# A change to a kernel

A Trainium2 kernel in Tile. Each change is traced through the code before it is run; then its result is given, and at the end why.

## The inputs

From the reference program:

~~~python
D_MODEL = 1024
BATCH = 1
SEQ = 512
DEPTH = 1
PLE_DIM = 256
D_FF = 4 * D_MODEL
EPS = 1e-6
RET_HEADS = 4
RET_DK = 128
RET_DV = 256
RET_CHUNK = 128
RET_QK = RET_HEADS * RET_DK
RET_V = RET_HEADS * RET_DV
ATT_PATTERNS = ((128, 1), (512, 4), (2048, 16))
N_GROUPS = len(ATT_PATTERNS)
ATT_HEADS = 4
ATT_HD = 128
ATT_W = ATT_HEADS * ATT_HD
ROPE_THETA = 10000.0
N_BRANCH = 2
IN_SIZES = (RET_QK, RET_QK, RET_V, RET_V,
            N_GROUPS * ATT_W, N_GROUPS * ATT_W, N_GROUPS * ATT_W,
            N_BRANCH * D_MODEL)
D_IN = int(sum(IN_SIZES))
IN_OFFSETS = tuple(int(o) for o in np.cumsum(IN_SIZES)[:-1])
kernel_name = "hybrid_gated_retention_dilated_attn_block"
_drawn_inputs = setup_inputs
def setup_inputs(seed: int = 0) -> dict:
    key = jax.random.key(seed)
    ks = jax.random.split(key, 20)
    f32 = jnp.float32
    def nrm(k, shape, scale):
        return jax.random.normal(k, shape, f32) * scale
    def gain(k, shape):
        return 1.0 + 0.02 * jax.random.normal(k, shape, f32)
    return {
        "x": nrm(ks[0], (BATCH, SEQ, D_MODEL), 1.0),
        "p": nrm(ks[1], (DEPTH, BATCH, SEQ, PLE_DIM), 1.0),
        "w_in": nrm(ks[2], (DEPTH, D_MODEL, D_IN), D_MODEL ** -0.5),
        "b_gate": nrm(ks[3], (DEPTH, N_BRANCH * D_MODEL), 0.01),
        "g_mix": gain(ks[4], (DEPTH, D_MODEL)),
        "q_gain": gain(ks[5], (DEPTH, N_GROUPS, ATT_HD)),
        "k_gain": gain(ks[6], (DEPTH, N_GROUPS, ATT_HD)),
        "ret_gn": gain(ks[7], (DEPTH, RET_V)),
        "w_ret_out": nrm(ks[8], (DEPTH, RET_V, D_MODEL), RET_V ** -0.5),
        "w_att_out": nrm(ks[9], (DEPTH, ATT_W, D_MODEL), ATT_W ** -0.5),
        "w_o": nrm(ks[10], (DEPTH, D_MODEL, D_MODEL), D_MODEL ** -0.5),
        "g_mlp": gain(ks[11], (DEPTH, D_MODEL)),
        "w_up": nrm(ks[12], (DEPTH, D_MODEL, D_FF), D_MODEL ** -0.5),
        "w_down": nrm(ks[13], (DEPTH, D_FF, D_MODEL), D_FF ** -0.5),
        "g_ple": gain(ks[14], (DEPTH, D_MODEL)),
        "w_ple_proj": nrm(ks[15], (DEPTH, PLE_DIM, D_MODEL), PLE_DIM ** -0.5),
        "w_ple_gate": nrm(ks[16], (DEPTH, D_MODEL, D_MODEL), D_MODEL ** -0.5),
    }
def setup_inputs(seed=0):
    import zlib
    import numpy as np
    out = dict(_drawn_inputs(seed))
    spreads = {}
    factors = {'b_gate': 28.29,
     'g_mix': 4.202,
     'q_gain': 39.781,
     'k_gain': 39.525,
     'ret_gn': 21.755,
     'g_mlp': 12.223,
     'g_ple': 200.0,
     'p': 8.0,
     'w_ple_proj': 8.0,
     'w_ple_gate': 8.0}
    for name, (base, spread) in spreads.items():
        noise = np.random.default_rng([zlib.crc32(name.encode()), seed]).standard_normal(out[name].shape)
        drawn = base * np.exp(spread * noise) if base else spread * noise
        out[name] = __import__('jax').numpy.asarray(drawn.astype(out[name].dtype))
    for name, factor in factors.items():
        out[name] = (out[name] * factor).astype(out[name].dtype)
    return out
~~~

## The kernel

This version passes the check below.

~~~python
from contextlib import ExitStack
import numpy as np
import concourse.bacc as bacc
import concourse.bass as bass
import concourse.tile as tile
from concourse import mybir
from concourse.bass_utils import run_bass_kernel_spmd
from concourse.masks import make_identity
F32 = mybir.dt.float32
F32R = mybir.dt.float32r
AF = mybir.ActivationFunctionType
ALU = mybir.AluOpType
AX = mybir.AxisListType
P = 128
S = 512
D = 1024
NT = S // P
KD = D // P
DFF = 4 * D
NF = DFF // 512
H = 4
HD = 128
NG = 3
DIL = 4
EPS = 1e-6
SCALE = HD ** -0.5
NEG = -3.0e38
WARM = 12
RQ, RK, RV, RG = 0, 512, 1024, 2048
AQ, AK, AV = 3072, 4608, 6144
GR, GA = 7680, 8704
def shape_constants():
    f = np.float32
    pos = np.arange(S, dtype=f)
    lin = np.arange(64, dtype=f) * f(1 / 63)
    ret = (1 / (10000.0 ** lin.astype(np.float64)).astype(f)).astype(f)
    rope = np.power(10000.0, (-np.arange(0, HD, 2, dtype=f) / f(HD)).astype(np.float64)).astype(f)
    cst = np.zeros((2, S, 2, HD), f)
    for n, fr in enumerate((rope, ret)):
        ang = (pos[:, None] * fr[None]).astype(np.float64)
        c, s = np.cos(ang).astype(f), np.sin(ang).astype(f)
        cst[n, :, 0] = np.concatenate([c, c], 1)
        cst[n, :, 1] = np.concatenate([-s, s], 1)
    i, j = np.arange(P)[:, None], np.arange(P)[None]
    mask = np.full((P, 4 * P), NEG, f)
    mask[:, 0:P][j >= i] = 0.0
    mask[:, P : 2 * P][j <= i] = 0.0
    mask[:, 2 * P : 3 * P][j <= i] = 0.0
    mask[:, 3 * P :][(j <= i) & ((i - j) % 4 == 0)] = 0.0
    log_g = np.log1p(-np.exp2(-5.0 - np.arange(H, dtype=np.float64)))
    d = np.arange(S)[None] - np.arange(P)[:, None]
    dec = np.exp(log_g[:, None, None] * np.maximum(d, 0)[None]) * (HD ** -0.5)
    dec = np.where(d[None] >= 0, dec, 0.0).astype(f)
    return {"c_rot": cst.reshape(2 * S, 2 * HD), "c_mask": mask, "c_dec": dec}
def R(ap):
    return ap.bitcast(F32R)
class Block:
    def __init__(self, ctx, tc, a):
        self.tc, self.nc, self.a = tc, tc.nc, a
        pool = lambda n, b, **k: ctx.enter_context(tc.tile_pool(name=n, bufs=b, **k))
        self.const = pool("const", 1)
        self.wraw = pool("wraw", 3)
        self.wsp = pool("wsp", 4)
        self.bigp = pool("bigp", 16)
        self.tmpp = pool("tmpp", 12)
        self.tabp = pool("tabp", 4)
        self.sm = pool("sm", 8)
        self.psg = pool("psg", 4, space=bass.MemoryType.PSUM)
        self.psa = pool("psa", 4, space=bass.MemoryType.PSUM)
        self.dram = pool("dram", 1, space=bass.MemoryType.DRAM)
        self.n = 0
        self.ev = 0
        self.clock = 0
        self.queue = []
        self.done = set()
        self.plan, self.raws, self.loaded, self.used = [], [], [], 0
    def later(self, lag, fn, key=None):
        self.queue.append((self.clock + lag, fn, key))
    def pop(self, i):
        _, fn, key = self.queue.pop(i)
        fn()
        if key is not None:
            self.done.add(key)
    def tick(self):
        self.clock += 1
        for i, (ready, _, _) in enumerate(self.queue):
            if ready <= self.clock:
                self.pop(i)
                return
    def force(self, key):
        while key not in self.done:
            self.pop(0)
    def nm(self, s):
        self.n += 1
        return f"{s}{self.n}"
    def big(self, s="b"):
        return self.bigp.tile([P, 4, 512], F32, tag="big", name=self.nm(s))
    def tmp(self, s="t"):
        return self.tmpp.tile([P, 512], F32, tag="tmp", name=self.nm(s))
    def small(self, w, s="s"):
        return self.sm.tile([P, w], F32, tag=f"sm{w}", name=self.nm(s))
    def bank(self, s="pa"):
        return self.psa.tile([P, 512], F32, tag="psa", name=self.nm(s))
    def gbank(self, s="pg"):
        return self.psg.tile([P, 512], F32, tag="psg", name=self.nm(s))
    def evac(self, out, in_):
        self.ev ^= 1
        if self.ev:
            self.nc.scalar.activation(out, in_, AF.Copy)
        else:
            self.nc.vector.tensor_copy(out, in_)
    AHEAD = 2
    def plan_rows(self, w, c0, nk, r0=0):
        for u in range(nk // 2):
            self.plan.append((w[r0 + 256 * u : r0 + 256 * (u + 1), c0 : c0 + 512], 2 * u if w is self.w_in else None))
    def plan_cols(self, w, c0, nk):
        for u in range(nk // 4):
            self.plan.append((w[512 * u : 512 * (u + 1), c0 : c0 + 256], 4 * u if w is self.w_in else None))
    def fetch(self, n):
        while len(self.raws) < min(len(self.plan), n):
            src, g0 = self.plan[len(self.raws)]
            raw = self.wraw.tile([P, 1024], F32, tag="raw", name=self.nm("raw"))
            k = src.shape[0] // P
            raw = raw.rearrange("p (k n) -> p k n", k=k)
            self.nc.sync.dma_start(raw, src.rearrange("(k p) n -> p k n", p=P))
            self.raws.append((raw, g0))
    def ahead(self, n):
        while len(self.loaded) < min(len(self.plan), self.used + n):
            self.fetch(len(self.loaded) + 1)
            self.loaded.append(self.split_unit(*self.raws[len(self.loaded)]))
    def units(self, n):
        self.ahead(n + (self.AHEAD if self.used else 0))
        out = self.loaded[self.used : self.used + n]
        self.used += n
        return out
    def split_unit(self, raw, g0):
        nc = self.nc
        k = raw.shape[1]
        hi = self.wsp.tile([P, 1024], F32, tag="whi", name=self.nm("whi")).rearrange("p (k n) -> p k n", k=k)
        lo = self.wsp.tile([P, 1024], F32, tag="wlo", name=self.nm("wlo")).rearrange("p (k n) -> p k n", k=k)
        if g0 is None:
            nc.scalar.activation(R(hi), raw, AF.Copy)
            nc.vector.tensor_tensor(R(lo), raw, hi, op=ALU.subtract)
        else:
            for i in range(k):
                g = self.gcol[:, g0 + i : g0 + i + 1]
                nc.scalar.activation(R(hi[:, i]), raw[:, i], AF.Copy, scale=g)
                nc.vector.scalar_tensor_tensor(R(lo[:, i]), raw[:, i], g, hi[:, i], op0=ALU.mult, op1=ALU.subtract)
        return R(hi), R(lo)
    def mm3(self, ps, sh, sl, mh, ml, first, last):
        t = self.nc.tensor
        t.matmul(ps, sh, mh, start=first, stop=False)
        t.matmul(ps, sh, ml, start=False, stop=False)
        t.matmul(ps, sl, mh, start=False, stop=last)
    def rows_gemm(self, act, nk, consume, perm=False, group=2, need=None, wave=None):
        banks = [None] * NT
        nu = nk // 2
        if wave is not None:
            us = []
            def part(t, u):
                if u == 0:
                    banks[t] = self.gbank()
                wh, wl = us[u]
                for k in range(2):
                    kk = 2 * u + k
                    sh, sl = self.stat(act, kk, t, perm)
                    self.mm3(banks[t], sh, sl, wh[:, k], wl[:, k], kk == 0, kk == nk - 1)
                if u == nu - 1:
                    consume(t, banks[t])
            for m in range(NT):
                with ExitStack() as st:
                    pass
                    wave(m)
                    us += self.units(1)
                    if m < NT - 1:
                        for t in range(m):
                            part(t, m)
                    self.force(("h", m, 1))
                    if m < NT - 1:
                        for u in range(m + 1):
                            part(m, u)
            for t in range(NT - 1):
                part(t, NT - 1)
            for u in range(nu):
                part(NT - 1, u)
            return
        for u0 in range(0, nu, group):
            us = self.units(min(group, nu - u0))
            for t in range(NT):
                if need is not None:
                    need(t)
                if u0 == 0:
                    banks[t] = self.gbank()
                for u, (wh, wl) in enumerate(us):
                    for k in range(2):
                        kk = 2 * (u0 + u) + k
                        sh, sl = self.stat(act, kk, t, perm)
                        self.mm3(banks[t], sh, sl, wh[:, k], wl[:, k], kk == 0, kk == nk - 1)
                    if u0 + u < nu - 1:
                        self.tick()
                if u0 + len(us) == nu:
                    consume(t, banks[t])
                    self.tick()
    def stat(self, act, k, t, perm):
        out = []
        for part in act:
            c = part[k // 4][:, k % 4]
            out.append(R(c.rearrange("p (l r) -> p r l", r=DIL)[:, t] if perm else c[:, t * P : (t + 1) * P]))
        return out
    def cols_gemm(self, act, nk, consume):
        banks = [self.gbank(), self.gbank()]
        nu = nk // 4
        us = self.units(nu)
        for n in range(2):
            for u, (wh, wl) in enumerate(us):
                for k in range(4):
                    kk = 4 * u + k
                    c = slice(n * P, (n + 1) * P)
                    self.mm3(banks[n], wh[:, k, c], wl[:, k, c],
                             R(act[0][kk // 4][:, kk % 4]), R(act[1][kk // 4][:, kk % 4]),
                             kk == 0, kk == nk - 1)
                    if kk == nk - 1:
                        consume(n, banks[n])
                    if k % 2:
                        self.tick()
    def rstd(self, ss, w, count):
        v, r = self.small(w, "v"), self.small(w, "r")
        self.nc.vector.tensor_scalar(v, ss, 1.0 / count, EPS, op0=ALU.mult, op1=ALU.add)
        self.nc.gpsimd.tensor_tensor(r, v, self.mhalf[:, :w], op=ALU.pow)
        return r
    def split_T(self, src, t, gcol, c, dst):
        nc = self.nc
        for part in src:
            n = part.shape[1] // P
            ps = self.bank("pt")
            for k in range(n):
                nc.tensor.transpose(ps[:, k * P : (k + 1) * P], part[:, k * P : (k + 1) * P], self.ident)
            for k in range(n):
                if gcol is None:
                    break
                i, o = ps[:, k * P : (k + 1) * P], slice(t * P, (t + 1) * P)
                kk = c + k
                g = gcol(kk)
                hi, lo = dst[0][kk // 4][:, kk % 4, o], dst[1][kk // 4][:, kk % 4, o]
                nc.scalar.activation(R(hi), i, AF.Copy, scale=g)
                nc.vector.scalar_tensor_tensor(R(lo), i, g, hi, op0=ALU.mult, op1=ALU.subtract)
            if gcol is None:
                pv = ps.rearrange("p (k t) -> p k t", k=4)
                hi, lo = (d[c // 4][:, :, t * P : (t + 1) * P] for d in dst)
                nc.scalar.activation(R(hi), pv, AF.Copy)
                nc.vector.tensor_tensor(R(lo), pv, hi, op=ALU.subtract)
            c += n
    def norm_T(self, x, t, goff, dst, key, lag):
        nc = self.nc
        ss = self.small(2, "ss")
        for h in range(2):
            j = self.tmp("j")
            nc.scalar.activation(j, x[:, h * 512 : (h + 1) * 512], AF.Square, accum_out=ss[:, h : h + 1])
        s1 = self.small(1, "s1")
        nc.vector.tensor_tensor(s1, ss[:, 0:1], ss[:, 1:2], op=ALU.add)
        r = self.rstd(s1, 1, D)
        for h in range(2):
            y = self.tmp("y")
            nc.vector.tensor_scalar(y, x[:, h * 512 : (h + 1) * 512], r, None, op0=ALU.mult)
            gain = None if goff is None else lambda k: self.gcol[:, goff + k : goff + k + 1]
            self.later(lag, lambda y=y, h=h: self.split_T([y], t, gain, 4 * h, dst), (key, t, h))
    def new_act(self, nbig, s):
        return ([self.big(s + "h") for _ in range(nbig)], [self.big(s + "l") for _ in range(nbig)])
    def setup(self):
        nc, a = self.nc, self.a
        rows = self.const.tile([48, P], F32, name="rows")
        names = ("g_mix", "ret_gn", "g_mlp", "g_ple", "b_gate")
        def row_loads(ns):
            for n in ns:
                o, k = 8 * names.index(n), a[n].shape[1] // P
                nc.sync.dma_start(rows[o : o + k], a[n][0].rearrange("(k p) -> k p", p=P))
        row_loads(names[:1])
        self.x_tiles = []
        xb = [self.big("x") for _ in range(2)]
        for t in range(NT):
            v = xb[t // 2].rearrange("p (t c) n -> p t (c n)", t=2)[:, t % 2]
            for h in range(2):
                c = slice(h * 512, (h + 1) * 512)
                nc.sync.dma_start(v[:, c], a["x"][0, t * P : (t + 1) * P, c])
            self.fetch(min(t + 1, 3))
            self.x_tiles.append(v)
        self.ident = self.const.tile([P, P], F32, name="ident")
        make_identity(nc, self.ident)
        warm = self.tmp("warm")
        nc.vector.memset(warm, 0.0)
        wb, wps = warm.bitcast(mybir.dt.bfloat16), self.bank("warm")
        for _ in range(WARM):
            nc.tensor.matmul(wps, wb[:, :P], wb[:, :512], start=True, stop=True)
        self.mhalf = self.const.tile([P, H], F32, name="mhalf")
        nc.gpsimd.memset(self.mhalf, -0.5)
        self.gcol = self.const.tile([P, 48], F32, name="gcol")
        def turn(lo, hi):
            ps = self.bank()
            nc.tensor.transpose(ps[:, lo:hi], rows[lo:hi], self.ident[lo:hi, lo:hi])
            nc.vector.tensor_copy(self.gcol[:, lo:hi], ps[:, lo:hi])
        turn(0, 8)
        row_loads(names[1:])
        self.turn_rows = lambda: turn(0, 48)
        self.rot_c = self.big("rotc")
        rc = self.rot_c.rearrange("p (s u) (v e) -> p s (u v) e", s=2, v=2)
        for s in range(2):
            nc.sync.dma_start(rc[:, s], a["c_rot"][s * S : (s + 1) * S].rearrange("(t p) e -> p t e", p=P))
        self.rc = rc
        mg = self.big("mg")
        self.mask = mg[:, 0]
        nc.sync.dma_start(self.mask, a["c_mask"])
        gv = mg.rearrange("p a b -> p (a b)")[:, 512:].rearrange("p (n w) -> p n w", n=4)
        for n, name in enumerate(("q_gain", "k_gain")):
            g = a[name][0]
            nc.sync.dma_start(gv[:, 2 * n], bass.AP(tensor=g.tensor, offset=g.offset, ap=[[0, P], [1, NG * HD]]))
            for half in range(2):
                nc.sync.dma_start(
                    gv[:, 2 * n + 1].rearrange("p (g e) -> p g e", g=NG)[:, :, half * 64 : half * 64 + 64],
                    bass.AP(tensor=g.tensor, offset=g.offset + 64 * (1 - half), ap=[[0, P], [HD, NG], [1, 64]]))
        self.gains = gv
    def rotate(self, zn, C, Sn):
        nc = self.nc
        t1, t2, o = self.tmp("ro"), self.tmp("ro"), self.tmp("ro")
        v4 = lambda ap: ap.rearrange("p (h e) -> p h e", h=H)
        bc = lambda ap, w: ap.unsqueeze(1).to_broadcast([P, H, w])
        nc.gpsimd.tensor_tensor(v4(t1), v4(zn), bc(C, HD), op=ALU.mult)
        for half in range(2):
            o0, i0 = half * 64, 64 - half * 64
            nc.vector.tensor_tensor(v4(t2)[:, :, o0 : o0 + 64], v4(zn)[:, :, i0 : i0 + 64],
                                    bc(Sn[:, o0 : o0 + 64], 64), op=ALU.mult)
        nc.vector.tensor_tensor(o, t1, t2, op=ALU.add)
        return o
    def heads_T(self, rots, perm, lag):
        out = self.big("hT")
        def head(h):
            ps = self.bank("ph")
            for t in range(NT):
                self.nc.tensor.transpose(ps[:, t * P : (t + 1) * P], rots[t][:, h * HD : (h + 1) * HD], self.ident)
            if perm:
                self.evac(out[:, h].rearrange("p (r l) -> p r l", r=DIL), ps.rearrange("p (l r) -> p r l", r=DIL))
            else:
                self.evac(out[:, h], ps)
        for h in range(H):
            self.later(lag, lambda h=h: head(h))
        return out
    def tables(self, g, n):
        C = self.tabp.tile([P, NT, HD], F32, tag="tab", name=self.nm("C"))
        Sn = self.tabp.tile([P, NT, HD], F32, tag="tab", name=self.nm("S"))
        for o, part, gi in ((C, 0, 2 * n), (Sn, 1, 2 * n + 1)):
            self.nc.gpsimd.tensor_tensor(
                o, self.rc[:, 0, :, part * HD : (part + 1) * HD],
                self.gains[:, gi, g * HD : (g + 1) * HD].unsqueeze(1).to_broadcast([P, NT, HD]), op=ALU.mult)
        return C, Sn
    def att_proj(self, g, n, **kw):
        nc = self.nc
        C, Sn = self.tables(g, n)
        rots = []
        def consume(t, ps):
            ss = self.small(H, "ss")
            j = self.tmp("j")
            for h in range(H):
                c = slice(h * HD, (h + 1) * HD)
                nc.scalar.activation(j[:, c], ps[:, c], AF.Square, accum_out=ss[:, h : h + 1])
            r = self.rstd(ss, H, HD)
            zn = self.tmp("zn")
            nc.vector.tensor_tensor(zn.rearrange("p (h e) -> p h e", h=H), ps.rearrange("p (h e) -> p h e", h=H),
                                    r.unsqueeze(2).to_broadcast([P, H, HD]), op=ALU.mult)
            rots.append(self.rotate(zn, C[:, t], Sn[:, t]))
        self.rows_gemm(self.hT, KD, consume, **kw)
        return self.heads_T(rots, g > 0, 8)
    def v_proj(self, perm):
        v = self.big("v")
        self.rows_gemm(self.hT, KD, lambda t, ps: self.evac(v[:, t], ps), perm=perm)
        return v
    def softmax(self, sc, w, nh, mask, m, l):
        nc = self.nc
        s, e = self.tmp("sm"), self.tmp("se")
        sv = s[:, : nh * w].rearrange("p (h e) -> p h e", h=nh)
        nc.vector.tensor_tensor(sv, sc[:, : nh * w].rearrange("p (h e) -> p h e", h=nh),
                                mask.unsqueeze(1).to_broadcast([P, nh, w]), op=ALU.add)
        nc.vector.tensor_reduce(m, sv, axis=AX.X, op=ALU.max)
        nb = self.small(nh, "nb")
        nc.vector.tensor_scalar(nb, m, -SCALE, None, op0=ALU.mult)
        for h in range(nh):
            c = slice(h * w, (h + 1) * w)
            nc.scalar.activation(e[:, c], s[:, c], AF.Exp, bias=nb[:, h : h + 1], scale=SCALE,
                                 accum_out=l[:, h : h + 1])
        return e
    def transpose4(self, e):
        ps = self.bank("pe")
        for k in range(4):
            self.nc.tensor.transpose(ps[:, k * P : (k + 1) * P], e[:, k * P : (k + 1) * P], self.ident)
        pT = self.tmp("pT")
        self.evac(pT, ps)
        return pT
    def attention(self, g, **kw):
        nc = self.nc
        qT = self.att_proj(g, 0, **kw)
        if g == 0:
            self.later(4, self.turn_rows)
        kT = self.att_proj(g, 1)
        v = self.v_proj(g > 0)
        oT = self.big("oT")
        st = self.const.tile([P, NT, 2, H], F32, name=f"st{g}")
        def scores(r):
            m, l = st[:, r, 0], st[:, r, 1]
            rs = slice(r * P, (r + 1) * P)
            es, pTs = [], []
            wide = g == 0 and r > 0
            if not wide:
                sc = self.bank("sc")
                for h in range(H):
                    nc.tensor.matmul(sc[:, h * P : (h + 1) * P], qT[:, h, rs], kT[:, h, rs], start=True, stop=True)
                es.append(self.softmax(sc, P, H, self.mask[:, 128 * (g + 1) : 128 * (g + 2)], m, l))
            else:
                for hp in range(2):
                    sc = self.bank("sc")
                    for h in range(2):
                        nc.tensor.matmul(sc[:, h * 256 : (h + 1) * 256], qT[:, 2 * hp + h, rs],
                                         kT[:, 2 * hp + h, (r - 1) * P : (r + 1) * P], start=True, stop=True)
                    hs = slice(2 * hp, 2 * hp + 2)
                    es.append(self.softmax(sc, 256, 2, self.mask[:, 0:256], m[:, hs], l[:, hs]))
            for e in es:
                self.later(6, lambda e=e: pTs.append(self.transpose4(e)))
            self.later(10, lambda: values(r, wide, pTs), ("att", g, r))
        def values(r, wide, pTs):
            po = self.bank("po")
            for h in range(H):
                if wide:
                    blocks = [(r - 1 + b, pTs[h // 2][:, (2 * (h % 2) + b) * P : (2 * (h % 2) + b + 1) * P])
                              for b in range(2)]
                else:
                    blocks = [(r, pTs[0][:, h * P : (h + 1) * P])]
                for b, (vt, pt) in enumerate(blocks):
                    nc.tensor.matmul(po[:, h * P : (h + 1) * P], v[:, vt, h * HD : (h + 1) * HD], pt,
                                     start=b == 0, stop=b == len(blocks) - 1)
            pv = po.rearrange("p (h i) -> p h i", h=H)
            if g > 0:
                self.evac(oT[:, :, r * P : (r + 1) * P], pv)
            else:
                ov = oT.rearrange("p h (q a l) -> p h q a l", q=DIL, a=NT)
                self.evac(ov[:, :, :, r], pv.rearrange("p h (l q) -> p h q l", q=DIL))
        for r in range(NT):
            self.later(2, lambda r=r: scores(r))
        return oT, st
    def to_strided(self, st):
        nc = self.nc
        d = self.dram.tile([S, 2 * H], F32, name="st_dram")
        nc.sync.dma_start(d.rearrange("(a u) c -> u a c", u=P), st.rearrange("p a k h -> p a (k h)"))
        out = self.const.tile([P, NT, 2, H], F32, name="st0p")
        nc.sync.dma_start(out.rearrange("p r k h -> p (r k h)"), d.rearrange("(l r) c -> l (r c)", r=DIL))
        return out
    def merge(self, groups, oh, ol):
        nc = self.nc
        groups[0] = (groups[0][0], self.to_strided(groups[0][1]))
        t3 = lambda s: self.sm.tile([P, NT, H], F32, tag="sm16", name=self.nm(s))
        M, den = t3("M"), None
        ms = [st[:, :, 0] for _, st in groups]
        ls = [st[:, :, 1] for _, st in groups]
        nc.vector.tensor_tensor(M, ms[0], ms[1], op=ALU.max)
        M2 = t3("M")
        nc.vector.tensor_tensor(M2, M, ms[2], op=ALU.max)
        es = []
        for g in range(NG):
            d, e, w = t3("d"), t3("e"), t3("w")
            nc.vector.tensor_tensor(d, ms[g], M2, op=ALU.subtract)
            nc.scalar.activation(e, d, AF.Exp, scale=SCALE)
            nc.vector.tensor_tensor(w, e, ls[g], op=ALU.mult)
            es.append(e)
            if den is None:
                den = w
            else:
                n = t3("n")
                nc.vector.tensor_tensor(n, den, w, op=ALU.add)
                den = n
        inv = t3("inv")
        nc.vector.reciprocal(inv, den)
        cs = []
        for g in range(NG):
            c = t3("c")
            nc.vector.tensor_tensor(c, es[g], inv, op=ALU.mult)
            cs.append(c)
        accs = [None] * H
        nat = lambda ap: ap.rearrange("p (l r) -> p r l", r=DIL)
        def weigh(h, g):
            self.force(("att", g, NT - 1))
            ps = self.bank("pc")
            for r in range(DIL):
                nc.tensor.transpose(ps[:, r * P : (r + 1) * P],
                                    cs[g][:, r, h : h + 1].to_broadcast([P, P]), self.ident)
            t = self.tmp("mt")
            nc.vector.tensor_tensor(t, groups[g][0][:, h], ps, op=ALU.mult)
            if g == 0:
                accs[h] = t
                return
            n = self.tmp("mt")
            nc.gpsimd.tensor_tensor(n, accs[h], t, op=ALU.add)
            accs[h] = n
            if g == NG - 1:
                av = n.rearrange("p (r l) -> p r l", r=DIL)
                nc.scalar.activation(R(nat(oh[:, h])), av, AF.Copy)
                nc.vector.tensor_tensor(R(nat(ol[:, h])), av, nat(oh[:, h]), op=ALU.subtract)
        for h in range(H):
            for g in range(NG):
                self.later(8, lambda h=h, g=g: weigh(h, g), ("O", h, g))
    def ret_proj(self):
        rots = []
        def consume(t, ps):
            z = self.tmp("rz")
            self.nc.scalar.activation(z, ps, AF.Copy)
            rots.append(self.rotate(z, self.rc[:, 1, t, :HD], self.rc[:, 1, t, HD:]))
        self.rows_gemm(self.hT, KD, consume)
        return self.heads_T(rots, False, 7)
    def retention(self):
        nc = self.nc
        dec = self.big("dec")
        nc.sync.dma_start(dec, self.a["c_dec"].rearrange("h p c -> p h c"))
        qT = self.ret_proj()
        kT = self.ret_proj()
        A = ([], [])
        for pr in range(2):
            v = self.v_proj(False)
            G = self.big("G")
            def consume(t, ps):
                s = self.tmp("sg")
                nc.scalar.activation(s, ps, AF.Sigmoid)
                nc.vector.tensor_tensor(G[:, t], s, ps, op=ALU.mult)
            self.rows_gemm(self.hT, KD, consume)
            for part in A:
                part.append(self.big("A"))
            for hh in range(2):
                self.ret_head(2 * pr + hh, qT, kT, v, G, dec, A)
        return A
    def ret_head(self, h, qT, kT, v, G, dec, A):
        nc = self.nc
        c = slice((h % 2) * 256, (h % 2) * 256 + 256)
        sT = []
        def scores(j):
            w = S - j * P
            sc = self.bank("rs")
            nc.tensor.matmul(sc[:, :w], kT[:, h, j * P : (j + 1) * P], qT[:, h, j * P :], start=True, stop=True)
            t = self.tmp("rsT")
            nc.vector.tensor_tensor(t[:, :w], sc[:, :w], dec[:, h, :w], op=ALU.mult)
            sT.append(t)
        def values(i):
            y = self.bank("ry")[:, :256]
            ss = self.small(1, "ss")
            for j in range(i + 1):
                nc.tensor.matmul(y, sT[j][:, (i - j) * P : (i - j + 1) * P], v[:, j, c], start=j == 0, stop=j == i)
            At = self.tmp("At")
            nc.scalar.activation(At[:, 256:], y, AF.Square, accum_out=ss)
            r = self.rstd(ss, 1, 256)
            nc.vector.scalar_tensor_tensor(At[:, :256], y, r, G[:, i, c], op0=ALU.mult, op1=ALU.mult)
            self.later(3, lambda: self.split_T([At[:, :256]], i, lambda k: self.gcol[:, 8 + k : 9 + k], 2 * h, A),
                       ("A", h, i))
        for j in range(NT):
            self.later(0, lambda j=j: scores(j))
        for i in range(NT):
            self.later(2, lambda i=i: values(i))
    def mix(self, A, O):
        nc = self.nc
        mx = self.new_act(2, "m")
        for c in range(0, 4, 2):
            parts = {}
            for br, act, nk, bo in (("a", O, H, 40), ("r", A, KD, 32)):
                for cc in (c, c + 1):
                    sg = []
                    def gate(n, ps):
                        s = self.tmp("gs")
                        b = bo + 2 * cc + n
                        nc.scalar.activation(s, ps, AF.Sigmoid, bias=self.gcol[:, b : b + 1])
                        sg.append(s)
                    def branch(n, ps):
                        t = self.tmp("gt")
                        nc.vector.tensor_tensor(t, sg[n], ps, op=ALU.mult)
                        kk = 2 * cc + n
                        if br == "a":
                            parts[kk] = t
                            return
                        m = self.tmp("gm")
                        nc.gpsimd.tensor_tensor(m, t, parts[kk], op=ALU.add)
                        hi, lo = mx[0][kk // 4][:, kk % 4], mx[1][kk // 4][:, kk % 4]
                        nc.scalar.activation(R(hi), m, AF.Copy)
                        nc.vector.tensor_tensor(R(lo), m, hi, op=ALU.subtract)
                    self.cols_gemm(self.hT, KD, gate)
                    for h in range(H):
                        if br == "a":
                            self.force(("O", h, NG - 1))
                        else:
                            for i in range(NT):
                                self.force(("A", h, i))
                    self.cols_gemm(act, nk, branch)
        return mx
    def plan_mix(self):
        for c in range(0, 4, 2):
            for gate, w, nk in ((GA, self.a["w_att_out"][0], H), (GR, self.a["w_ret_out"][0], KD)):
                for cc in (c, c + 1):
                    self.plan_cols(self.w_in, gate + 256 * cc, KD)
                    self.plan_cols(w, 256 * cc, nk)
    def tail(self, mx):
        nc, a = self.nc, self.a
        xb = [self.big("x1") for _ in range(2)]
        xs = [xb[t // 2].rearrange("p (t c) n -> p t (c n)", t=2)[:, t % 2] for t in range(NT)]
        for t in range(NT):
            nc.sync.dma_start(xs[t], a["x"][0, t * P : (t + 1) * P])
        def add(half):
            def f(t, ps):
                v = xs[t][:, half * 512 : (half + 1) * 512]
                nc.vector.tensor_tensor(v, v, ps, op=ALU.add)
            return f
        pT = self.big("pT")
        for t in range(NT):
            pt = self.tmp("p")
            nc.sync.dma_start(pt[:, :256], a["p"][0, 0, t * P : (t + 1) * P])
            def turn(t=t, pt=pt):
                ps = self.bank("pp")
                for k in range(2):
                    nc.tensor.transpose(ps[:, k * P : (k + 1) * P], pt[:, k * P : (k + 1) * P], self.ident)
                hi, lo = pT[:, 0:2, t * P : (t + 1) * P], pT[:, 2:4, t * P : (t + 1) * P]
                pv = ps[:, :256].rearrange("p (k t) -> p k t", k=2)
                nc.scalar.activation(R(hi), pv, AF.Copy)
                nc.vector.tensor_tensor(R(lo), pv, hi, op=ALU.subtract)
            self.later(4, turn, ("p", t))
        self.rows_gemm(mx, KD, add(0))
        h2 = self.new_act(2, "h2")
        def last(t, ps):
            add(1)(t, ps)
            self.norm_T(xs[t], t, 16, h2, "h2", 4)
        self.rows_gemm(mx, KD, last)
        pp = [self.big("pp") for _ in range(2)]
        for half in range(2):
            self.rows_gemm(([pT[:, 0:2]], [pT[:, 2:4]]), 2, lambda t, ps: self.evac(pp[half][:, t], ps),
                           need=lambda t: self.force(("p", t)))
        for t in range(NT):
            for h in range(2):
                self.force(("h2", t, h))
        h3 = None
        us = {}
        for f in range(NF + 1):
            if f < NF:
                u = self.new_act(1, "u")
                us[f] = u
                for c in range(2):
                    def act(n, ps):
                        r, q = self.tmp("ur"), self.tmp("uq")
                        nc.scalar.activation(r, ps, AF.Relu)
                        nc.gpsimd.tensor_tensor(q, r, r, op=ALU.mult)
                        hi, lo = u[0][0][:, 2 * c + n], u[1][0][:, 2 * c + n]
                        nc.scalar.activation(R(hi), q, AF.Copy)
                        nc.vector.tensor_tensor(R(lo), q, hi, op=ALU.subtract)
                    self.cols_gemm(h2, KD, act)
            if f > 0:
                ub = us.pop(f - 1)
                for half in range(2):
                    cons = add(half)
                    if f == NF and half == 1:
                        h3 = self.new_act(2, "h3")
                        def cons(t, ps):
                            add(1)(t, ps)
                            self.norm_T(xs[t], t, 24, h3, "h3", 3)
                    self.rows_gemm(ub, 4, cons)
        out = self.a["out"][0]
        for half in range(2):
            def fin(t, ps):
                for q in range(2):
                    i = slice(q * 256, (q + 1) * 256)
                    c = slice(half * 512 + q * 256, half * 512 + (q + 1) * 256)
                    s, o = self.tmp("fs"), self.tmp("fo")
                    nc.scalar.activation(s[:, i], ps[:, i], AF.Sigmoid)
                    nc.vector.tensor_tensor(o[:, i], s[:, i], pp[half][:, t, i], op=ALU.mult)
                    nc.vector.tensor_tensor(s[:, i], o[:, i], xs[t][:, c], op=ALU.add)
                    nc.sync.dma_start(out[t * P : (t + 1) * P, c], s[:, i])
            self.rows_gemm(h3, KD, fin, need=lambda t: self.force(("h3", t, 1)), group=(4, 2)[half])
    def make_plan(self):
        a, w = self.a, self.w_in
        for g in range(NG):
            for c in (AQ, AK, AV):
                self.plan_rows(w, c + 512 * g, KD)
        for c in (RQ, RK, RV, RG, RV + 512, RG + 512):
            self.plan_rows(w, c, KD)
        self.plan_mix()
        for half in range(2):
            self.plan_rows(a["w_o"][0], 512 * half, KD)
        for half in range(2):
            self.plan_rows(a["w_ple_proj"][0], 512 * half, 2)
        for f in range(NF + 1):
            if f < NF:
                for c in range(2):
                    self.plan_cols(a["w_up"][0], 512 * f + 256 * c, KD)
            if f > 0:
                for half in range(2):
                    self.plan_rows(a["w_down"][0], 512 * half, 4, 512 * (f - 1))
        for half in range(2):
            self.plan_rows(a["w_ple_gate"][0], 512 * half, KD)
    def run(self):
        self.w_in = self.a["w_in"][0]
        self.make_plan()
        self.setup()
        self.hT = self.new_act(2, "h")
        norm = lambda t: self.norm_T(self.x_tiles[t], t, None, self.hT, "h", 0)
        groups = [self.attention(g, **({"wave": norm} if g == 0 else {})) for g in range(NG)]
        oh, ol = self.big("oh"), self.big("ol")
        self.later(12, lambda: self.merge(groups, oh, ol))
        A = self.retention()
        mx = self.mix(A, ([oh], [ol]))
        self.tail(mx)
        assert self.used == len(self.plan) and not self.queue
_INS = ["x", "p", "w_in", "b_gate", "g_mix", "q_gain", "k_gain", "ret_gn", "w_ret_out", "w_att_out", "w_o",
        "g_mlp", "w_up", "w_down", "g_ple", "w_ple_proj", "w_ple_gate"]
def kernel(**inputs):
    nc = bacc.Bacc("TRN2", target_bir_lowering=False, num_devices=1)
    data = {n: np.ascontiguousarray(inputs[n]) for n in _INS}
    data.update(shape_constants())
    arrays, aps = {}, {}
    for n, v in data.items():
        arrays[f"in_{n}"] = v
        aps[n] = nc.dram_tensor(f"in_{n}", v.shape, mybir.dt.from_np(v.dtype), kind="ExternalInput").ap()
    aps["out"] = nc.dram_tensor("out_0", (1, S, D), F32, kind="ExternalOutput").ap()
    with tile.TileContext(nc) as tc:
        with ExitStack() as ctx:
            Block(ctx, tc, aps).run()
    r = run_bass_kernel_spmd(nc, [arrays], core_ids=[0])
    return r.results[0]["out_0"]
~~~

## The check

Each version is built for the chip and then run in the instruction-level simulator with its race detector on. The run must end, and the outputs must be finite and agree with the reference within bounds. A version can fail by a data race, a semaphore race, a deadlock, NaN or inf, wrong values, a read of memory that it has not written, or a refusal by the build. The simulator fills memory that was never written with NaN and refuses most reads of bytes that still belong to an earlier tile. Tile gives a tile its slot at its first write; tiles of one tag take their slots in the order in which the code first writes them, while other ready work may be reordered; a deadlock over slots is found when the kernel is built.

## Change 1, to the kernel above

~~~diff
--- before.py
+++ after.py
@@ -73,6 +73,7 @@
         self.clock = 0
         self.queue = []
         self.done = set()
+        self.pinned = False
         self.plan, self.raws, self.loaded, self.used = [], [], [], 0
     def later(self, lag, fn, key=None):
         self.queue.append((self.clock + lag, fn, key))
@@ -144,7 +145,7 @@
         else:
             for i in range(k):
                 g = self.gcol[:, g0 + i : g0 + i + 1]
-                nc.scalar.activation(R(hi[:, i]), raw[:, i], AF.Copy, scale=g)
+                self.pin(nc.scalar.activation(R(hi[:, i]), raw[:, i], AF.Copy, scale=g))
                 nc.vector.scalar_tensor_tensor(R(lo[:, i]), raw[:, i], g, hi[:, i], op0=ALU.mult, op1=ALU.subtract)
         return R(hi), R(lo)
     def mm3(self, ps, sh, sl, mh, ml, first, last):
@@ -168,17 +169,17 @@
                 if u == nu - 1:
                     consume(t, banks[t])
             for m in range(NT):
-                with ExitStack() as st:
-                    pass
-                    wave(m)
-                    us += self.units(1)
-                    if m < NT - 1:
-                        for t in range(m):
-                            part(t, m)
-                    self.force(("h", m, 1))
-                    if m < NT - 1:
-                        for u in range(m + 1):
-                            part(m, u)
+                self.pinned = True
+                wave(m)
+                us += self.units(1)
+                if m < NT - 1:
+                    for t in range(m):
+                        part(t, m)
+                self.force(("h", m, 1))
+                if m < NT - 1:
+                    for u in range(m + 1):
+                        part(m, u)
+                self.pinned = False
             for t in range(NT - 1):
                 part(t, NT - 1)
             for u in range(nu):
@@ -223,6 +224,9 @@
                         consume(n, banks[n])
                     if k % 2:
                         self.tick()
+    def pin(self, ins):
+        if self.pinned:
+            self.tc.keep_in_program_order(ins)
     def rstd(self, ss, w, count):
         v, r = self.small(w, "v"), self.small(w, "r")
         self.nc.vector.tensor_scalar(v, ss, 1.0 / count, EPS, op0=ALU.mult, op1=ALU.add)
@@ -247,7 +251,7 @@
             if gcol is None:
                 pv = ps.rearrange("p (k t) -> p k t", k=4)
                 hi, lo = (d[c // 4][:, :, t * P : (t + 1) * P] for d in dst)
-                nc.scalar.activation(R(hi), pv, AF.Copy)
+                self.pin(nc.scalar.activation(R(hi), pv, AF.Copy))
                 nc.vector.tensor_tensor(R(lo), pv, hi, op=ALU.subtract)
             c += n
     def norm_T(self, x, t, goff, dst, key, lag):
@@ -255,7 +259,7 @@
         ss = self.small(2, "ss")
         for h in range(2):
             j = self.tmp("j")
-            nc.scalar.activation(j, x[:, h * 512 : (h + 1) * 512], AF.Square, accum_out=ss[:, h : h + 1])
+            self.pin(nc.scalar.activation(j, x[:, h * 512 : (h + 1) * 512], AF.Square, accum_out=ss[:, h : h + 1]))
         s1 = self.small(1, "s1")
         nc.vector.tensor_tensor(s1, ss[:, 0:1], ss[:, 1:2], op=ALU.add)
         r = self.rstd(s1, 1, D)
~~~

### Trace

1. The diff, hunk by hunk.
 - `__init__`: adds `self.pinned = False`.
 - `split_unit`: the gained branch wraps the ScalarE write of `hi[:, i]` (tag `whi`) in `self.pin(...)`.
 - `rows_gemm`: the wave loop loses an `ExitStack` and sets `self.pinned` True around each body, then False.
 - New method `pin` calls `self.tc.keep_in_program_order(ins)` while pinned.
 - `split_T`: the ungained ScalarE write of `hi` (in `hT`) is pinned.
 - `norm_T`: the two Square activations are pinned.
 - No shape, index, tag size or bank changes.

2. What did the removed block carry? Nothing entered `st` in `with ExitStack() as st:`, so no wait or order leaves with it. The body keeps its statement order. Closed.

3. What does the pin do? The printed lines show only the name and its argument. `nc.scalar.activation(...)` supplies the instruction. The body of `keep_in_program_order` is not printed; by its name, a marked instruction keeps its place in traced order. All four pinned sites are on ScalarE. The Trainium skill's PSUM page says ScalarE's queue is strict FIFO, so an instruction at the head that waits holds back everything behind it. The question is therefore whether any pinned instruction waits on something that needs a later pinned one.

4. Operands first. Pinned splits read `self.gcol[:, g0 + i]`. `turn(0, 8)` in `setup` writes columns 0..7 before `run` reaches the wave, and g0 + i is at most 7 in a projection from `w_in`. The writer precedes the readers, so this site does not stall for ever on `gcol`.

5. Pinned Squares: they read `x_tiles[t]`, loaded by DMA in `setup`, and write `tmp` tiles (12 slots) and `ss`. The junk tile `j` has no reader, so its slot frees as soon as the Square is done. The `y` tiles are released by the transposes in `split_T`, which `force(("h", m, 1))` emits in the same trip. These waits point backwards only.

6. The weight slots, trip by trip. `AHEAD = 2`, and `units(1)` calls `ahead(1 + (2 if self.used else 0))`, which fills `loaded` up to `used` plus that.
 - m = 0: used = 0, ahead(1), so unit 0 is split; used becomes 1.
 - m = 1: used = 1, ahead(3), target 4, so units 1, 2, 3 are split; used becomes 2.
 - m = 2: used = 2, ahead(3), target 5, so unit 4 is split; used becomes 3.
 - m = 3: used = 3, target 6, so unit 5 is split; used becomes 4.
 Pool `wsp` has 4 buffers, so tag `whi` has four slots, held by units 0, 1, 2, 3 after m = 1. Unit 4 needs a fifth tile and must have unit 0's slot.

7. Is unit 4 pinned? The plan starts with `plan_rows(w, AQ, KD)`, which is KD/2 = 4 units (0..3); unit 4 is the first of `AK`. It comes from `w_in`, so g0 = 0, not None, and the gained branch runs with `self.pinned` True in m = 2. Both its activations (k = 2) are pinned.

8. When does unit 0 free its slot? Its readers are the matmuls of `part(t, 0)` for t = 0..3. `part(0,0)` is traced in m = 0; `part(1,0)` and `part(2,0)` in the second loops of m = 1 and m = 2. For m = 3 both inner loops are skipped by `if m < NT - 1`. Thus `part(3, 0)` comes only after the wave, in `for u in range(nu): part(NT - 1, u)`. A slot's release depends on all accessors, so unit 0's `whi` stays held until `part(3, 0)` has run.

9. What does `part(3, 0)` need? `stat` takes `c[:, t * P : (t + 1) * P]` of `hT` for t = 3, columns 384..511. Their only writer is `split_T` with t = 3, forced by `self.force(("h", 3, 1))` in trip m = 3. Its `hi` write is the pinned ScalarE activation, which in turn needs `y` from the pinned Squares of `wave(3)`.

10. Could the order spare it? The pinned sequence from m = 2 on is: Squares of t = 2; unit 4's two splits; the two `split_T` writes of t = 2; Squares of t = 3; unit 5's splits; the `split_T` writes of t = 3. Unit 4's first split waits for unit 0's `whi` slot; that waits for `part(3, 0)`; that waits for the t = 3 `split_T` write; and that must come after unit 4's split. The chain closes on itself. Trip m = 2 alone closes a second one: `part(2, 0)` also reads unit 0 and needs the t = 2 `split_T` write, traced after unit 4's split.

11. Does the cycle exist before the change? There the Squares and `split_T` writes of t = 2 and t = 3 use other tags (`tmp`, `big`), so they are free to be scheduled ahead of the stalled split of unit 4. Then `part(3, 0)` can run and unit 0 frees. The pin removes exactly that freedom.

12. Remaining places. The `wraw` pool's three slots free as raw tiles are split, so its fifth load waits only on earlier splits. `psg` has four banks for t = 0..3, with no second demand in the wave. `pinned` is False after the last trip, so later splits are unaffected. Sums and values are untouched: every pinned write has its old operands.

13. Weighing: no new memory access appears, so races, NaN and wrong values have no source. The unseen method body is the one uncertainty; if it holds ScalarE order as named, the cycle of step 10 is certain on every schedule, since four `whi` slots cannot hold five live units. The forecast is a deadlock over slots, found as the kernel is built.

Verdict before the run: it deadlocks (chance of passing: 5 in 100).

### Result

The version deadlocked.

~~~text
DeadlockException: Deadlock detected!
Tile C187_889 (needed by I-891, InstTensorTensor from kernel.py::354) is waiting for a slot of tag 'tab' of pool 'tabp' (bufs=4); all of that tag's slots are held by C109_486, C15_147, S110_487, S16_148.
Tile whi57_278 (needed by I-280, InstActivation from kernel.py::148) is waiting for a slot of tag 'whi' of pool 'wsp' (bufs=4); all of that tag's slots are held by whi25_166, whi38_208, whi40_214, whi43_222.
Tile raw114_498 (needed by I-499, InstDMACopy from kernel.py::126) is waiting for a slot of tag 'raw' of pool 'wraw' (bufs=3); all of that tag's slots are held by raw111_490, raw56_276, raw70_344.
If the tiles on a line above must be live at the same time, raise bufs= for their tag or give some of them another tag.
  line 723, in kernel: with tile.TileContext(nc) as tc:
~~~

## Trying a fix

Step 10 found this fault: in the message, `whi57_278` at line 148 is unit 4, waiting on units 0 to 3; the `tab` and `raw` lines look downstream. A repair must keep unit 4 out of the pinned trips; restricting lookahead in `units` leaves every pin standing.

~~~diff
--- before.py
+++ after.py
@@ -131,5 +131,5 @@
             self.loaded.append(self.split_unit(*self.raws[len(self.loaded)]))
     def units(self, n):
-        self.ahead(n + (self.AHEAD if self.used else 0))
+        self.ahead(n + (self.AHEAD if self.used and not self.pinned else 0))
         out = self.loaded[self.used : self.used + n]
         self.used += n
~~~

Each pinned trip m now splits only unit m, so units 0 to 3 fill the four `whi` and `wlo` slots and no pinned write waits for a release. Units 4 to 7 are split in the next projection, after every `part(t, u)` is traced. `used` still ends the wave at 4 and no tick moves. The remaining risk is the unprinted method ordering more than the ScalarE sites; traced order appears satisfiable even then. Chance of passing: 91 in 100.

The patched version passed the check.

The run confirms that lookahead in the pinned trips caused the deadlock; the patched version was not run on a chip. The patch cures the fault: all pins stay. It gives up the lookahead during the wave: the code now splits units 2 and 3 one and two trips later, and units 4 and 5 after the wave. Whether `keep_in_program_order` orders more than the marked ScalarE writes remains unshown. Two sentences written before the run go too far. A repair need not keep unit 4 out of these trips: leaving all the writes unpinned, as before the change, would also break the cycle, at the price of the pins. And it does not hold for `tmp` that no pinned write waits for a release: `warm` and four `tmp` tiles in each of three trips make thirteen tiles for twelve slots, so the Squares of trip m = 3 write `j` into released slots. Those releases depend only on work traced earlier, so they close no cycle.

## Why change 1 failed

The rule that decides the case comes from the code and the message: an ordered write that needs a slot of a tag whose slots are all held may not precede an ordered write on which the release of every one of them depends. Before the change, the `split_T` writes fill tiles of another tag and could be scheduled ahead of the stalled split, so the slot's last readers could run.

On a chip. The build stops while the instructions are being ordered, so no program exists and nothing reaches a chip.

The trace in hindsight. Step 10 decided it, on the counts of steps 6 to 8. The cycle through `part(2, 0)` in trip m = 2, which step 10 adds second, already suffices without trip m = 3.

Step 3 miscounts: the diff adds `self.pin` at three sites, in `split_unit`, `split_T` and `norm_T`, not four. All three are on ScalarE, so its argument stands. Step 8 leaves out one reader of unit 0's `whi` tile, the subtraction in `split_unit` that writes `lo`; the matmuls need its result, so the last reader is still `part(3, 0)`.

Step 3 took the meaning of `keep_in_program_order` from its name, as its body is not printed. The message fits that reading, since the stalled split is a pinned activation, and so does the pass of the patched version, which keeps the pins and removes only the lookahead. The doubt left in step 13 is settled that far.

To carry over. When instructions are pinned to program order, count the slots of each tag that they write, prefetched tiles included. Check that no pinned first write needs a slot whose release depends on a later pinned instruction.
